# A change to a kernel

A Trainium2 kernel in raw Bass. Each change is traced through the code before it is run; then its result is given, and at the end why.

## The inputs

From the reference program:

~~~python
D_MODEL = 1024
BATCH = 1
SEQ = 256
DEPTH = 2
N_HEADS = 16
N_KV_GROUPS = 2
HEADS_PER_GROUP = N_HEADS // N_KV_GROUPS
HEAD_DIM = 64
N_KV_PARTS = 6
N_BRANCH = 3
L_CMP = 32
STRIDE_CMP = 16
L_SLC = 64
N_SEL = 16
WINDOW = 512
Q_CHUNK = 64
CONV_WIDTH = 31
FFN_HIDDEN = -(-(8 * D_MODEL) // (3 * 256)) * 256
EPS = 1e-6
NEG = -1e30
FORCE = 1e9
DEPTH_2 = 1
N_MEM = 256
D_MIX = D_MODEL
ML_HEADS = 4
ML_DH = D_MIX // 2 // ML_HEADS
ML_W = ML_HEADS * ML_DH
ML_CHUNK = 64
CONV_W = 4
FX_HEADS = 8
FX_DH = (D_MIX - ML_W) // FX_HEADS
FX_W = FX_HEADS * FX_DH
Q_BLOCK = 128
X_HEADS = 4
X_DH = D_MODEL // X_HEADS
D_FF = 4 * D_MODEL
IN_SIZES = (2 * ML_W, ML_W, ML_W, ML_HEADS, ML_HEADS, FX_W, FX_W, FX_W, FX_HEADS)
IN_COLS = 4 * ML_W + 2 * ML_HEADS + 3 * FX_W + FX_HEADS
_drawn_inputs = setup_inputs
def setup_inputs(seed=0):
    out = dict(first_inputs(seed))
    for name, value in second_inputs(seed + 1).items():
        if name != "x":
            out[name + "_2"] = value
    return out
def setup_inputs(seed=0):
    import zlib
    import numpy as np
    out = dict(_drawn_inputs(seed))
    spreads = {}
    factors = {'a_ln_b': 3.12,
     'cmp_pos_k': 8.0,
     'b_norm': 4.921,
     'ml_conv_b_2': 8.0,
     'ml_b_i_2': 64.0,
     'ml_b_f_2': 34.936,
     'fx_b_f_2': 26.168,
     'ln_x_2': 5.077,
     'ln_mem_2': 3.583}
    for name, (base, spread) in spreads.items():
        noise = np.random.default_rng([zlib.crc32(name.encode()), seed]).standard_normal(out[name].shape)
        drawn = base * np.exp(spread * noise) if base else spread * noise
        out[name] = __import__('jax').numpy.asarray(drawn.astype(out[name].dtype))
    for name, factor in factors.items():
        out[name] = (out[name] * factor).astype(out[name].dtype)
    return out
~~~

## The kernel

This version passes the check below. Parts that the changes do not touch are left out, as marked.

~~~python
from contextlib import ExitStack
import concourse.bass as bass
from concourse import mybir
F32 = mybir.dt.float32
F32R = mybir.dt.float32r
ACT = mybir.ActivationFunctionType
ALU = mybir.AluOpType
AX = mybir.AxisListType
P = 128
S, D = 256, 1024
TT = S // P
KT = D // P
EPS = 1e-6
NEG = -1e30
TAPS, TAPS2 = 31, 4
# ... lines 16 to 25 left out
SLOT = 2048
# ... lines 27 to 29 left out
VECS = [("a_norm", 8), ("a_pw1_b", 16), ("a_dw_b", 8), ("a_ln_g", 8), ("a_ln_b", 8),
        ("kv_norm", 8), ("b_norm", 8), ("ffn_norm", 16), ("final_norm", 8), ("ln1_2", 8),
        ("ml_conv_b_2", 8), ("ln_x_2", 8), ("ln_mem_2", 8), ("ln2_2", 8)]
CONV, FFN0, NSA, FFN1, MEM, MID, IN2, CROSS, FF, LAST = range(10)
def build_kernel(nc, a, out):
    col, n = {}, 0
    for name, rows in VECS:
        col[name] = n
# ... lines 38 to 40 left out
    with ctx:
# ... lines 42 to 45 left out
        def sem(name):
            return ctx.enter_context(nc.semaphore(name))
# ... lines 48 to 50 left out
        scaled = sb("scaled", [P, TT, D])
        xn_both = sb("xn", [P, 2, KT, S], F32R)
        xn = xn_both[:, 0, :, :], xn_both[:, 1, :, :]
# ... lines 54 to 56 left out
        PAD = TAPS - 1
# ... lines 58 to 64 left out
        ident = sb("ident", [P, P])
        ones = sb("ones", [P, P])
        mean_w = sb("mean_w", [P, P])
        vecT = sb("vecT", [P, P])
# ... lines 69 to 75 left out
        eps_col = sb("eps_col", [P, 1])
        posT = sb("posT", [P, 2, 32])
        soft = sb("soft", [P, 3, 800])
        softf = soft[:, :, :].rearrange("p a b -> p (a b)")
        pt = sb("pt", [P, 2, 1024])
        ptf = pt[:, :, :].rearrange("p a b -> p (a b)")
        ssq = sb("ssq", [P, 20])
        msq = sb("msq", [P, 20])
        root_diag = sb("root_diag", [P, TT, P])
        rstd = sb("rstd", [P, 20])
# ... lines 86 to 101 left out
        bank = [ctx.enter_context(nc.psum_tensor(f"bank{i}", [P, 512], F32)) for i in range(8)]
# ... lines 103 to 113 left out
        vecs = ptf[:, 0:P]
        taps = vf[0:TAPS + TAPS2, 0:D]
# ... lines 116 to 165 left out
        vecs_loaded = sem("vecs_loaded")
        taps_loaded = sem("taps_loaded")
        pos_loaded = sem("pos_loaded")
        vecs_loaded_pool = sem("vecs_loaded_pool")
# ... lines 170 to 191 left out
        consts_built = sem("consts_built")
        bias_built = sem("bias_built")
        h_ready = sem("h_ready")
        ss_ready = sem("ss_ready")
        ms_ready = sem("ms_ready")
        rstd_ready = sem("rstd_ready")
        root_diag_ready = sem("root_diag_ready")
# ... lines 199 to 203 left out
        turned = sem("turned")
        xn_ready = sem("xn_ready")
        acc_done = sem("acc_done")
        out_ready = sem("out_ready")
        pre_turned = sem("pre_turned")
        pre_copied = sem("pre_copied")
# ... lines 210 to 215 stand in the diff
        conv_out = sem("conv_out")
        bias_loaded = sem("bias_loaded")
        bias_added = sem("bias_added")
        tiles_summed = sem("tiles_summed")
        offset_ready = sem("offset_ready")
# ... lines 221 to 282 left out
        chunks, chunk_of, freed, is_split, used_cols = [], {}, [], [], []
        def chunk(stage, parts, by=None, to_split=True, cols=SLOT):
            chunk_of.setdefault(stage, []).append(len(chunks))
            used_cols.append(cols)
            chunks.append(parts)
            freed.append(by or (slots_used, 1 + sum(sm is slots_used for sm, _ in freed)))
            is_split.append(to_split)
        def kn(s, n, k=KT):
            return s[:, 0:k * n].rearrange("p (k n) -> p k n", n=n)
        def by_rows(w):
            return w.rearrange("(k p) n -> p k n", p=P)
        def wide(stage, w, start, width, by=None):
            chunk(stage, [(lambda s: kn(s, width), by_rows(w)[:, :, start:start + width])], by,
                  cols=KT * width)
        def pair(stage, w, start, other, by):
            chunk(stage, [(lambda s, b=b: kn(s, 256)[:, :, P * b:P * b + P], by_rows(w)[:, :, c:c + P])
                          for b, c in enumerate((start, other))], by)
        def half_rows(stage, w, start, by):
            for k in range(2):
                chunk(stage, [(lambda s: kn(s, 512, 4), by_rows(w)[:, 4 * k:4 * k + 4, start:start + 512])],
                      by if k else None)
        def tall(stage, w, k, acc, tiles):
            chunk(stage, [(lambda s: kn(s, D, 2), by_rows(w)[:, k:k + 2, :])],
                  (acc_done, acc) if k + 2 == tiles else None)
        def residual(stage, w, acc):
            for c in range(2):
# ... lines 309 to 316 stand in the diff
            for g in range(FC + 1):
                if g < FC:
                    for ft in (2 * g, 2 * g + 1):
                        pair(stage + "_in", w, P * ft, F + P * ft, (up_done, UP0[stage] + ft + 1))
                if g:
# ... lines 322 to 326 left out
        def phi_chunk(b, name):
            chunk("phi", [(lambda s, q=q: s[DH * q:DH * q + DH, 0:16 * DH].rearrange("p (m e) -> p m e", e=DH),
# ... lines 329 to 332 left out
        wide("gates", a["b_w_in"][0], D, 48, (q_done, 1))
# ... lines 334 to 347 left out
        chunk("rows", [(lambda s, n=n, m=m: kn(s, ROWS)[:, :, 32 * n:32 * n + m], by_rows(w_in2)[:, :, c0:c0 + m])
                       for n, (c0, m) in enumerate(((2048, 32), (2052, 32), (3592, 8)))], (in2_done, 12), cols=KT * ROWS)
# ... lines 350 to 370 left out
            def through(c):
                while at[0] <= min(c, len(chunks) - 1):
                    if is_split[at[0]]:
                        emit(at[0], nth[at[0]])
                    at[0] += 1
            return through
        stage_before = {FFN0: "pw2", NSA: "ffn0_out", FFN1: "b_out", MID: "ffn1_out", CROSS: "out2",
# ... lines 378 to 380 left out
        turning = [CONV, FFN0, NSA, FFN1, IN2, MEM, CROSS, FF]
        gains = {CONV: [("a_norm", 0)], FFN0: [("ffn_norm", 0)], NSA: [("kv_norm", 0), ("b_norm", 0)],
                 FFN1: [("ffn_norm", 8)], IN2: [("ln1_2", 0)], MEM: [("ln_mem_2", 0)],
                 CROSS: [("ln_x_2", 0)], FF: [("ln2_2", 0)]}
        xn_before, n = {}, 0
        for k in turning:
            xn_before[k] = n
            n += 4 * len(gains[k])
        h_order = [FFN0, NSA, FFN1, MID, IN2, CROSS, FF, LAST]
        residuals = [FFN0, NSA, FFN1, MID, CROSS, FF, LAST]
# ... lines 391 to 394 left out
        h_before, n = {}, 0
        for k in h_order:
            h_before[k] = n
            n += TT if k == IN2 else 2 * TT
        def h_part(k, t, c):
# ... lines 400 to 406 stand in the diff
            return 2 * t if k == FFN1 and c == 0 else 4 + 2 * t + c
        def tok(t):
            return slice(P * t, P * t + P)
        block = ctx.enter_context(nc.Block())
        vec_loads, tap_loads, pos_loads = [], [], []
        for name, rows in VECS:
            s = a[name]
# ... lines 414 to 425 stand in the diff
                sp.dma_start(h[:, t, :], a["x"][0].rearrange("(t p) n -> p t n", p=P)[:, t, :]
                             ).then_inc(x_loaded[t], 16)
            def shifted_copies(ft):
                n = CONV_PE.index(ft)
                slot = n % RING
                sp.wait_ge(u_stored[n], 16)
                if n == 0:
                    sp.wait_ge(quad_set, RING)
                if n >= RING:
                    sp.wait_ge(quad_done, n - RING + 1)
                for g in range(NQ):
                    w = SPAN - (g == NQ - 1)
# ... lines 438 to 444 stand in the diff
                if c == max(conv_at):
                    sp.wait_ge(quad_loaded[(len(CONV_PE) - 1) % RING], 16 * NQ * (len(CONV_PE) // RING))
                if c >= RAWS:
                    last = c - RAWS
                    if is_split[last]:
# ... lines 450 to 452 left out
                for place, src in parts:
                    sp.dma_start(place(raw[c % RAWS]), src).then_inc(raw_loaded[c % RAWS], 16)
            for t in range(TT):
                sp.wait_ge(out_ready, t + 1)
                sp.dma_start(out[0].rearrange("(t p) n -> p t n", p=P)[:, t, :],
                             scaled[:, t, :]).then_inc(out_stored, 16)
            sp.wait_ge(out_stored, 32)
        @block.gpsimd
        def _(pool):
            nc.gpsimd.memset(ident[:, :], 0.0).then_inc(pool_step, 1)
            nc.gpsimd.memset(nhalf[:, :], -0.5).then_inc(pool_step, 1)
            nc.gpsimd.memset(eps_col[:, :], EPS).then_inc(pool_step, 1)
            pool.wait_ge(pool_step, 3)
            nc.gpsimd.affine_select(out=ident[:, :], in_=ident[:, :], compare_op=ALU.not_equal, fill=1.0,
                                    base=0, pattern=[[-1, P]], channel_multiplier=1).then_inc(consts_built, 1)
            for dst, src in pool_loads:
                pool.dma_start(dst, src).then_inc(vecs_loaded_pool, 16)
            def root(k):
                for t in range(TT):
                    c = TT * k + t
                    pool.wait_ge(ss_ready, c + 1)
                    nc.gpsimd.tensor_scalar(msq[:, c:c + 1], ssq[:, c:c + 1], EPS, None,
                                            ALU.add).then_inc(ms_ready, 1)
# ... lines 476 to 482 stand in the diff
            nc.gpsimd.memset(valid[:, :], 1.0).then_inc(pool_step, 1)
            nc.gpsimd.memset(ones[:, :], 1.0).then_inc(pool_step, 1)
            nc.gpsimd.iota(dist8[:, 0:P], pattern=[[8, P]], base=0, channel_multiplier=-8,
                           allow_small_or_imprecise_dtypes=True).then_inc(pool_step, 1)
# ... lines 487 to 491 left out
            def mask(m, pattern, base, step):
                nc.gpsimd.affine_select(out=m, in_=m, compare_op=ALU.is_ge, fill=NEG, base=base,
                                        pattern=pattern, channel_multiplier=step).then_inc(consts_built, 1)
# ... lines 495 to 500 left out
            nc.gpsimd.affine_select(out=valid[:, :], in_=valid[:, :], compare_op=ALU.is_ge, fill=0.0,
                                    base=-31, pattern=[[0, 1]], channel_multiplier=1).then_inc(consts_built, 1)
            for n, ft in enumerate(CONV_PE):
                pool.wait_ge(glu_done, ft + 1)
                pool.dma_start(u_rows[ft], u[:, ft, :]).then_inc(u_stored[n], 16)
            root(FFN0)
            pool.wait_ge(h_ready, h_count(FFN0, 1))
            pool.wait_ge(consts_built, 9)
# ... lines 509 to 515 left out
            root(NSA)
# ... lines 517 to 521 left out
            for k in (FFN1, MEM, MID, IN2):
                root(k)
            pool.wait_ge(rstd_ready, TT * IN2 + TT)
            nc.gpsimd.tensor_tensor(rr[:, :], rstd[:, TT * MID:TT * MID + TT], rstd[:, TT * IN2:TT * IN2 + TT],
# ... lines 526 to 528 left out
                                    ALU.add).then_inc(ml_ms, 1)
            pool.wait_ge(ml_ms, 1)
            nc.gpsimd.tensor_tensor(den[:, 5, :], den[:, 4, :], nhalf[:, :], ALU.pow).then_inc(ml_rstd, 1)
            for k in (CROSS, FF, LAST):
                root(k)
# ... lines 534 to 541 stand in the diff
                if m >= SPLITS:
                    sc.wait_ge(*freed[of_split[m - SPLITS]])
                n = used_cols[c]
                nc.scalar.activation(split_slot[m % SPLITS][0][:, 0:n], raw[c % RAWS][:, 0:n],
                                     ACT.Copy).then_inc(split_hi, 1)
            through = splitter(split)
            def square(k, src, t, ready):
                sc.wait_ge(*ready)
                nc.scalar.activation(scaled[:, t, :], src[:, t, :], ACT.Square, scale=D ** -0.5,
                                     accum_out=ssq[:, TT * k + t:TT * k + t + 1]).then_inc(ss_ready, 1)
            def h_square(k, t):
                square(k, h, t, (h_ready, h_count(k, t)))
            def diagonals_of(k):
                before = diag_order.index(k) - 1
                if before >= 0:
                    last = diag_order[before]
                    sc.wait_ge(*((r_turned, r_order.index(last) + 1) if last in r_order else (turned, 4)))
                for t in range(TT):
                    if k == IN2:
                        sc.wait_ge(rr_ready, 1)
                        scale = rr[:, t:t + 1]
                    else:
                        sc.wait_ge(rstd_ready, TT * k + t + 1)
                        scale = rstd[:, TT * k + t:TT * k + t + 1]
                    nc.scalar.activation(root_diag[:, t, :], ident[:, :], ACT.Copy,
                                         scale=scale).then_inc(root_diag_ready, 1)
            def take_hi(k, which=0, ns=range(4)):
                name, off = gains[k][which]
                for n in ns:
                    if which == 0:
                        sc.wait_ge(turned, 4 * turning.index(k) + n + 1)
                    for kt in (2 * n, 2 * n + 1):
                        g = col[name] + off + kt
                        x = nc.scalar.activation(xn[0][:, kt, :], bank[n][:, S * (kt % 2):S * (kt % 2) + S], ACT.Copy,
                                                 scale=vecT[:, g:g + 1])
                    x.then_inc(xn_hi, 1)
            def boundary(k):
                last = last_before(added[k])
                through(last + (2 if k in (NSA, IN2) else 1))
                take_hi(k, ns=(0, 1))
                through(last + 2)
                h_square(added[k], 0)
# ... lines 584 to 594 stand in the diff
                sc.dma_start(dst, src).then_inc(pos_loaded, 16)
            sc.wait_ge(pre_copied, 1)
            take_hi(CONV)
            def conv_evac(n):
                ft = CONV_PE[n]
                sc.wait_ge(quad_done, n + 1)
                nc.scalar.activation(v[:, ft, :], bank[4 + n % 4][:, 0:S], ACT.Identity,
                                     bias=vecT[:, col["a_dw_b"] + ft:col["a_dw_b"] + ft + 1]
                                     ).then_inc(conv_out, 1)
            def square_about_pivot(j):
                sc.wait_ge(centred, j + 1)
                part = u[:, SQUARES[j], PAD:PAD + S]
                nc.scalar.activation(part, part, ACT.Square).then_inc(squared, 1)
            def small_loads():
                for b, name in enumerate(("phi_k_w2", "phi_v_w2")):
                    sc.dma_start(phi2[:, b, :], a[name]).then_inc(small_loaded, 16)
                sc.dma_start(gain_row[:, :], a["a_pw2_b"].broadcast_to([P, D])).then_inc(bias_loaded, 16)
                sc.wait_ge(pads_zero, 1)
                for b, (name, m) in enumerate((("fx_b_f_2", FXH), ("ml_b_f_2", MLH), ("ml_b_i_2", MLH))):
# ... lines 614 to 620 stand in the diff
                    small_loads()
# ... lines 622 to 628 stand in the diff
            nc.scalar.activation(msq[:, 18:19], eps_col[:, :], ACT.Sqrt)
            conv_evac(3)
            square_about_pivot(0)
            conv_evac(4)
            square_about_pivot(1)
            square_about_pivot(2)
            for t in range(TT):
                sc.wait_ge(quad_done, 6 + t)
                nc.scalar.activation(v[:, 7, tok(t)], bank[LAST_BANK[t]][:, tok(t)], ACT.Identity,
                                     bias=vecT[:, col["a_dw_b"] + 7:col["a_dw_b"] + 8]).then_inc(conv_out, 1)
            for t in range(TT):
                sc.wait_ge(centred, 4 + t)
                part = u[:, 7, PAD + P * t:PAD + P * t + P]
                nc.scalar.activation(part, part, ACT.Square).then_inc(squared, 1)
            sc.wait_ge(offset_ready, 1)
            nc.scalar.activation(offset, offset, ACT.Square).then_inc(offset_squared, 1)
            sc.wait_ge(var_ready, 1)
            nc.scalar.activation(ln_rstd, ln_rstd, ACT.Sqrt, bias=eps_col[:, :]).then_inc(std_ready, 1)
            nc.scalar.activation(msq[:, 17:18], eps_col[:, :], ACT.Silu)
            for t in range(TT):
                for ft in range(KT):
# ... lines 650 to 652 left out
                    nc.scalar.activation(v[:, ft, tok(t)], v[:, ft, tok(t)], ACT.Silu,
                                         bias=vecT[:, col["a_ln_b"] + ft:col["a_ln_b"] + ft + 1],
                                         scale=vecT[:, col["a_ln_g"] + ft:col["a_ln_g"] + ft + 1]
                                         ).then_inc(silu_ready, 1)
                    if first or ft % 2:
                        part = (slice(None), slice(ft if first else ft - 1, ft + 1), tok(t))
                        sc.wait_ge(silu_ready, n + 1)
                        nc.scalar.activation(xn[0][part], v[part], ACT.Copy).then_inc(silu_hi, 1)
            def ffn_act(which, between=None):
                stage = f"ffn{which}"
                def copy_gate(ft):
                    b = slice(S * (ft % 4), S * (ft % 4) + S)
                    sc.wait_ge(first_tile, WIDE0[stage] // 2 + ft + 1)
                    nc.scalar.activation(softf[:, b], bank[2 * (ft % 2)][:, 0:S], ACT.Copy).then_inc(half_copied, 1)
                def copy_up(ft):
                    b = slice(S * (ft % 4), S * (ft % 4) + S)
                    sc.wait_ge(up_done, UP0[stage] + ft + 1)
# ... lines 670 to 672 left out
                def silu(ft):
                    b = slice(S * (ft % 4), S * (ft % 4) + S)
                    sc.wait_ge(gate_scaled, FT * which + ft + 1)
                    nc.scalar.activation(softf[:, b], softf[:, b], ACT.Silu).then_inc(gate_act, 1)
                def hidden_hi(ft):
                    b = slice(S * (ft % 4), S * (ft % 4) + S)
                    sc.wait_ge(glu_done, UP0[stage] + ft + 1)
# ... lines 680 to 704 left out
            def nsa_exp(i):
                s = scores_of(i)
                sc.wait_ge(shifted, i + 1)
                for n, piece in enumerate(NSA_PIECES):
                    x = nc.scalar.activation(s[:, piece], s[:, piece], ACT.Exp, scale=-1.0,
                                             bias=nmax[:, i % 2, n:n + 1], accum_out=rsum[:, i % 2, n:n + 1])
# ... lines 711 to 760 left out
            def out_hi(pv, dst, src):
                sc.wait_ge(pv_done, pv)
                nc.scalar.activation(dst, src, ACT.Copy).then_inc(o_hi, 1)
# ... lines 764 to 780 left out
            sc.dma_start(gain_row[:, :], a["final_norm"].rearrange("(a n) -> a n", a=1)
                         .broadcast_to([P, D])).then_inc(gains_loaded, 16)
# ... lines 783 to 792 left out
            sc.dma_start(gain_row[:, :], a["ln_f_2"].rearrange("(a n) -> a n", a=1)
                         .broadcast_to([P, D])).then_inc(last_gain_loaded, 16)
# ... lines 795 to 826 left out
            def mlstm_exp(i):
# ... lines 828 to 830 left out
                nc.scalar.activation(w[:, S:3 * P], w[:, S:3 * P], ACT.Exp,
                                     bias=rcol[:, 1, i:i + 1]).then_inc(ml_exp, 1)
# ... lines 833 to 838 left out
            def fx_exp(i):
# ... lines 840 to 843 left out
                nc.scalar.activation(s[:, P:3 * P], s[:, P:3 * P], ACT.Exp, scale=-1.0,
                                     bias=nmax[:, i % 2, 1:2],
# ... lines 846 to 859 left out
            nc.scalar.activation(mlsq, num[:, :, 0:MLD], ACT.Square).then_inc(act_link, 1)
# ... lines 861 to 913 left out
            for g in range(D_FF // S):
                through(chunk_of["ff_in"][g] + 2)
                n = UP0["ff"] + g
                sc.wait_ge(up_done, n + 1)
# ... lines 918 to 923 left out
                sc.wait_ge(glu_done, n + 1)
# ... lines 925 to 932 left out
        def _(ve):
            links = [0]
            def link(x):
                links[0] += 1
                x.then_inc(dve_link, 1)
                ve.wait_ge(dve_link, links[0])
# ... lines 939 to 945 left out
            def take(k, which=0, ns=range(4)):
                name, off = gains[k][which]
                for n in ns:
                    ve.wait_ge(xn_hi, xn_before[k] + 4 * which + n + 1)
                    for kt in (2 * n, 2 * n + 1):
                        g = col[name] + off + kt
                        x = nc.vector.scalar_tensor_tensor(
                            out=xn[1][:, kt, :], in0=bank[n][:, S * (kt % 2):S * (kt % 2) + S],
                            scalar=vecT[:, g:g + 1], in1=xn[0][:, kt, :].bitcast(F32),
                            op0=ALU.mult, op1=ALU.subtract)
                    x.then_inc(xn_ready, 1)
            def add(k, t, c, scale=None):
                ve.wait_ge(acc_done, 4 * residuals.index(k) + ends(k).index((t, c)) + 1)
# ... lines 959 to 965 left out
            def boundary(k, of=None):
                a = added[k]
                last, scale = last_before(a), None
                if of is None:
# ... lines 970 to 972 left out
                    take(k, ns=(0, 1))
# ... lines 974 to 976 left out
                else:
                    scale = rstd[:, TT * of:TT * of + TT]
# ... lines 979 to 982 left out
                    take(k, ns=(0, 1))
                    add(a, 1, 1, scale)
                take(k, ns=(2, 3))
                through(last + 3)
            def copy_rows(k):
                ve.wait_ge(r_turned, r_order.index(k) + 1)
                link(nc.vector.tensor_copy(rows_r, bank[7][:, 0:S]))
            def by_rows_r(dst, src, f):
                return nc.vector.tensor_tensor(dst, src, rows_r.unsqueeze(1).broadcast_to([P, f, S]), ALU.mult)
            nc.vector.memset(gate_bias[:, :], 0.0).then_inc(pads_zero, 1)
# ... lines 993 to 1007 stand in the diff
                    out=u[:, ft, PAD:PAD + S], in0=bank[ft % 4][:, 0:S], scalar=vecT[:, b:b + 1],
# ... lines 1009 to 1014 stand in the diff
            ve.wait_ge(pre_copied, 2)
            for g in range(NQ):
                q = slice(QUAD * g, QUAD * g + QUAD)
                x = nc.vector.tensor_copy(quad_one[q, :], ident[q, q])
            link(x)
            ve.wait_ge(quad_taps_turned, 1)
            link(nc.vector.tensor_copy(quad_taps[:, :, :, :].rearrange("p a f j -> p (a f j)"),
                                       bank[7][:, 0:NQ * KT * ROUNDS]))
            link(nc.vector.memset(quad_taps[P - QUAD:P, :, :, ROUNDS - 1:ROUNDS], 0.0))
# ... lines 1024 to 1040 left out
            ve.wait_ge(glu_done, 2)
            taps_done, tap_done = 0, {}
            for j in range(TAPS):
                if j in glu_at:
                    glu_pw1(glu_at[j])
                    quad_weights(glu_at[j] - 2)
                    if glu_at[j] == 3:
                        ve.wait_ge(pre_turned, 3)
                        nc.vector.tensor_copy(posT[:, :, :].rearrange("p b l -> p (b l)"),
                                              bank[6][:, 0:64]).then_inc(pre_copied, 1)
# ... lines 1051 to 1056 left out
                for ft in CONV_DVE:
                    tap, dst, src = tapT[:, ft, j:j + 1], v[:, ft, :], u[:, ft, j:j + S]
                    b = col["a_dw_b"] + ft
                    if j == 0:
                        ve.wait_ge(glu_done, ft + 1)
# ... lines 1062 to 1118 left out
            def silu_low(g, t):
                tiles = [slice(2 * g, 2 * g + 2)] if g or t else [slice(0, 1), slice(1, 2)]
                for fts in tiles:
                    part = (slice(None), fts, tok(t))
                    ve.wait_ge(silu_hi, NORMED[t][fts.stop - 1])
                    less_hi(xn[1][part], v[part], xn[0][part]).then_inc(silu_lo, 1)
# ... lines 1125 to 1149 left out
            def scale_memory():
                for t in range(TT):
                    ve.wait_ge(rstd_ready, TT * MEM + t + 1)
                    nc.vector.tensor_scalar(memraw[:, t, :], memraw[:, t, :], rstd[:, TT * MEM + t:TT * MEM + t + 1],
                                            None, ALU.mult).then_inc(mem_scaled, 1)
            def glu(which, between=None):
# ... lines 1156 to 1166 left out
                def hidden(ft):
# ... lines 1168 to 1170 left out
                    nc.vector.tensor_tensor(ptf[:, b], ptf[:, b], softf[:, b], ALU.mult).then_inc(glu_done, 1)
# ... lines 1172 to 1221 left out
            for t in range(TT):
                nc.vector.tensor_scalar(vtok[:, t, :, :].rearrange("p b c -> p (b c)"), bank[6][:, S * t:S * t + S],
                                        rstd[:, TT * NSA + t:TT * NSA + t + 1], None, ALU.mult).then_inc(kv_dve, 1)
# ... lines 1225 to 1230 left out
            ve.wait_ge(consts_built, 9)
# ... lines 1232 to 1237 left out
            def nsa_shift(i):
# ... lines 1239 to 1242 left out
                for n, piece in enumerate(NSA_PIECES):
                    t, branch = n // 2, n % 2
                    if t == 0:
                        src, bias = bank[i % 2][:, piece], biases[:, i, 0:P]
                    else:
                        src, bias = bank[2 + i % 2][:, S * branch:S * branch + S], biases[:, i, P:3 * P]
# ... lines 1249 to 1252 left out
            def nsa_inverse(i):
                ve.wait_ge(exp_done, i + 1)
                nc.vector.reciprocal(rcol[:, i % 2, 0:4], rsum[:, i % 2, 0:4]).then_inc(inverse_ready, 1)
# ... lines 1256 to 1269 left out
            def nsa_out(ft):
                ve.wait_ge(o_hi, ft + 1)
                less_hi(xn[1][:, ft, :], bank[6 + ft % 2][:, 0:S], xn[0][:, ft, :]).then_inc(o_ready, 1)
# ... lines 1273 to 1326 left out
            ve.wait_ge(turned, 4 * turning.index(IN2) + 4)
            for t in range(TT):
                ve.wait_ge(rstd_ready, TT * MID + t + 1)
# ... lines 1330 to 1335 left out
            for group in range(2):
# ... lines 1337 to 1347 left out
                for j in range(TAPS2):
                    for f in range(4):
                        ft = 4 * group + f
                        src = u[:, ft, PAD - TAPS2 + 1 + j:PAD - TAPS2 + 1 + j + S]
# ... lines 1352 to 1439 left out
            def ml_shifted(i):
                ve.wait_ge(ml_score, i + 1)
                ve.wait_ge(consts_built, 9)
# ... lines 1443 to 1516 left out
            for i in range(FXH):
# ... lines 1518 to 1522 left out
                if i == FXH - 1:
                    for t in range(TT):
                        ve.wait_ge(o_hi, HEADS // 2 + FXH // 2 + t)
                        less_hi(xn[1][:, 0:MLH, tok(t)], bank[2 * t][:, :].rearrange("p (h c) -> p h c", h=MLH),
                                xn[0][:, 0:MLH, tok(t)]).then_inc(ml_ready, 1)
# ... lines 1528 to 1538 left out
            ve.wait_ge(rstd_ready, TT * CROSS + TT)
            nc.vector.tensor_scalar(rx[:, :], rstd[:, TT * CROSS:TT * CROSS + TT], XSCALE, None, ALU.mult).then_inc(rx_ready, 1)
# ... lines 1541 to 1548 left out
            def x_out(i):
                ve.wait_ge(o_hi, HEADS // 2 + FXH // 2 + TT + i + 1)
                less_hi(xn[1][:, 2 * i:2 * i + 2, :].rearrange("p f t -> p (f t)"), bank[i][:, :],
                        xn[0][:, 2 * i:2 * i + 2, :].rearrange("p f t -> p (f t)")).then_inc(o_ready, 1)
# ... lines 1553 to 1567 left out
            ve.wait_ge(rstd_ready, TT * FF + TT)
            root_ff = rstd[:, TT * FF:TT * FF + TT]
            nc.vector.tensor_tensor(r2[:, :], root_ff, root_ff, ALU.mult)
            for g in range(D_FF // S):
# ... lines 1572 to 1583 left out
                x.then_inc(glu_done, 1)
                f = (slice(None), slice(2 * (g % 2), 2 * (g % 2) + 2))
# ... lines 1586 to 1592 left out
            for t in range(TT):
                ve.wait_ge(rstd_ready, TT * LAST + t + 1)
                nc.vector.scalar_tensor_tensor(out=scaled[:, t, :], in0=h[:, t, :],
                                               scalar=rstd[:, TT * LAST + t:TT * LAST + t + 1], in1=gain_row[:, :],
                                               op0=ALU.mult, op1=ALU.mult).then_inc(out_ready, 1)
        @block.tensor
        def _(te):
            mm = nc.tensor.matmul
            turn_of = [0]
            def weights(stage, n, k, unsplit=False):
                c = chunk_of[stage][n]
                assert c == turn_of[0]
                turn_of[0] += 1
                if not is_split[c]:
                    te.wait_ge(raw_loaded[c % RAWS], loads_through(c))
                    return c, raw[c % RAWS]
                te.wait_ge(*lo_count(c))
                return c, [kn(s, used_cols[c] // k, k) for s in split_slot[nth[c] % SPLITS]]
            def used(c, x):
                x.then_inc(freed[c][0], 1)
            def mm3(dst, left, right, start, stop):
                mm(dst, left[0], right[0], start=start, stop=False)
                mm(dst, left[0], right[1], start=False, stop=False)
                return mm(dst, left[1], right[0], start=False, stop=stop)
# ... lines 1617 to 1633 stand in the diff
                    for kt in range(KT):
                        x = nc.tensor.transpose(bank[kt // 2][:, S * (kt % 2) + P * t:S * (kt % 2) + P * t + P],
                                                memraw[:, t, P * kt:P * kt + P], ident[:, :])
                        if t == TT - 1 and kt % 2:
                            x.then_inc(turned, 1)
            def turn_half(k, half):
                for t in range(TT):
                    te.wait_ge(h_ready, h_part(added[k], t, half))
                    for kt in range(4 * half, 4 * half + 4):
                        x = nc.tensor.transpose(bank[kt // 2][:, S * (kt % 2) + P * t:S * (kt % 2) + P * t + P],
                                                h[:, t, P * kt:P * kt + P], ident[:, :])
                        if t == TT - 1 and kt % 2:
                            x.then_inc(turned, 1)
            def scale_rows(k):
                te.wait_ge(root_diag_ready, TT * diag_order.index(k) + TT)
                for t in range(TT):
                    x = mm(bank[7][:, P * t:P * t + P], ones[:, :], root_diag[:, t, :], start=True, stop=True)
                x.then_inc(r_turned, 1)
            def first_pair(k, stage, b):
                c, w = weights(stage, 0, KT)
                for half in range(2):
                    for j in range(2):
                        for kt in range(4 * half, 4 * half + 4):
                            if j == 0 and kt % 2 == 0:
                                te.wait_ge(xn_ready, xn_before[k] + kt // 2 + 1)
                            x = mm3(bank[(b, 7)[j]][:, S * j:S * j + S], part(w, ALL, kt, slice(P * j, P * j + P)),
                                    part(xn, ALL, kt, ALL), kt == 0, kt == KT - 1)
                        if half == j == 0:
                            turn_half(k, 1)
                used(c, x)
            def features(dst, w, c0, ready=None):
                for kt in range(KT):
                    if ready is not None and kt % 2 == 0:
                        te.wait_ge(xn_ready, ready + kt // 2 + 1)
# ... lines 1668 to 1670 left out
            def both_halves(b, w, c0, kts=range(KT), ready=None):
                whole = bank[b][:, :].rearrange("p (e t) -> p e t", e=2)
                for kt in kts:
                    if ready is not None and kt % 2 == 0:
                        te.wait_ge(xn_ready, ready + kt // 2 + 1)
# ... lines 1676 to 1689 left out
            def first_wide_pair(k, stage):
# ... lines 1691 to 1694 left out
                both_halves(0, w, 0, range(4, KT), xn_before[k]).then_inc(first_tile, 1)
                used(c, both_halves(1, w, P, range(4, KT)))
            def tokens(dst, w, cols, t, k0=0, k1=KT, ready=None, left=None):
                for kt in range(k0, k1):
                    if ready:
                        te.wait_ge(*ready(kt))
# ... lines 1701 to 1704 left out
            def feature_pair(stage, n, b, before=None, ready=None):
                c, w = weights(stage, n, KT)
                if before:
                    te.wait_ge(*before)
                for j in range(2):
                    x = features(bank[b][:, S * j:S * j + S], w, P * j, ready if j == 0 else None)
                used(c, x)
# ... lines 1712 to 1720 left out
            def first_quarter(t, c, w):
                te.wait_ge(shifted, HEADS)
                x = tokens(bank[acc_bank(FFN1, t, 0)][:, :], w, ALL, t, 0, 4, ready=lambda kt: (o_ready, kt + 1))
                if t:
                    used(c, x)
            def residual_product(stage, following, ready=None, heads_in=None):
                for col_half in range(2):
                    for half in range(2):
                        if stage == "b_out" and col_half == half == 0:
                            continue
                        c, w = weights(stage, 2 * col_half + half, 4)
                        for t in range(TT):
                            dst = bank[acc_bank(following, t, col_half)][:, :]
                            x = tokens(dst, w, ALL, t, 4 * half, 4 * half + 4,
                                       ready=ready if col_half == 0 and t == 0 else None,
# ... lines 1736 to 1738 left out
                        if half == 0:
                            used(c, x)
                            if col_half:
                                turn_half(following, 0)
            def down(stage, g, count, ready, following):
                c, w = weights(stage, g, 2)
                te.wait_ge(ffa_ready, ready)
                for t, half in ends(added.get(following, LAST)):
                    if following and 2 * g + 2 == count and t == half == 1:
                        turn_half(following, 0)
                    for q in range(2):
                        kt = 2 * g + q
                        x = mm3(bank[4 + 2 * t + half][:, :], part(ffa, ALL, kt % 4, tok(t)),
                                part(w, ALL, q, slice(512 * half, 512 * half + 512)),
                                kt == 0, kt == count - 1)
                    if kt == count - 1:
                        x.then_inc(acc_done, 1)
# ... lines 1756 to 1767 stand in the diff
                    x = nc.tensor.transpose(bank[5][:, m * k:m * k + m], taps[:, P * k:P * k + P], ident[0:m, 0:m])
                x.then_inc(pre_turned, 1)
            def turn_positions():
                te.wait_ge(pos_loaded, 16 * len(pos_loads))
                for b in range(2):
                    x = nc.tensor.transpose(bank[6][:, 32 * b:32 * b + 32], pos[:, P * b:P * b + P], ident[0:32, 0:32])
                x.then_inc(pre_turned, 1)
            def turn_quads():
                te.wait_ge(pre_copied, 2)
                for q in range(NQ):
                    for g in range(NQ):
                        x = mm(bank[7][QUAD * g:QUAD * g + QUAD, KT * ROUNDS * q:KT * ROUNDS * q + KT * ROUNDS],
                               ident[:, QUAD * q:QUAD * q + QUAD], tapT[:, :, g:g + 4 * ROUNDS:4],
                               start=True, stop=True)
                x.then_inc(quad_taps_turned, 1)
            def conv(n):
                slot = n % RING
                te.wait_ge(quad_built, n + 1)
                if n == 2:
                    te.wait_ge(pre_copied, 3)
                te.wait_ge(quad_loaded[slot], 16 * NQ * (n // RING + 1))
                if n >= 4:
                    te.wait_ge(conv_out, n - 3)
                for j in range(ROUNDS):
                    for q in range(NQ):
                        x = mm(bank[4 + n % 4][QUAD * q:QUAD * q + QUAD, 0:S], quad_w[:, slot, q, j, :],
# ... lines 1794 to 1801 stand in the diff
                    turn_quads()
                if ft == 2:
                    turn_positions()
                if 4 <= ft < 7:
                    conv(ft - 4)
            def sum_over(b, tile, start, stop):
                return mm(bank[b][:, 0:S], mean_w[:, :], tile, start=start, stop=stop)
            te.wait_ge(consts_built, 9)
            te.wait_ge(glu_done, 5)
# ... lines 1811 to 1816 left out
            te.wait_ge(glu_done, KT)
# ... lines 1818 to 1823 left out
            for t in range(TT):
                for j in range(ROUNDS):
                    for q in range(NQ):
                        at = 4 * j + P * t
                        x = mm(bank[LAST_BANK[t]][QUAD * q:QUAD * q + QUAD, tok(t)], quad_w[:, 5 % RING, q, j, :],
# ... lines 1829 to 1919 left out
            te.wait_ge(xn_ready, xn_before[NSA] + 8)
# ... lines 1921 to 1969 left out
            def nsa_pv(p):
# ... lines 1971 to 1987 left out
                mm(bank[6 + p % 2][:, 0:S], cmp_v[j, g, :], cmp_t[j, g, :], start=False, stop=True).then_inc(pv_done, 2)
# ... lines 1989 to 2035 left out
            def mlstm_score(i):
# ... lines 2037 to 2041 left out
                mm(s[:, S:3 * P], v[:, 4 + i, P:S], v[:, i, P:S], start=True, stop=True).then_inc(ml_score, 1)
            def mlstm_pv(i):
# ... lines 2044 to 2049 left out
                mm(dst[:, MLV:2 * MLV], p[:, S:3 * P], mlv[:, 1, i, :], start=False, stop=True).then_inc(ml_num, 1)
# ... lines 2051 to 2209 left out
~~~

## The check

Each version is built for the chip and then run in the instruction-level simulator with its race detector on. The run must end, and the outputs must be finite and agree with the reference within bounds. A version can fail by a data race, a semaphore race, a deadlock, NaN or inf, wrong values, a read of memory that it has not written, or a refusal by the build. The simulator fills memory that was never written with NaN and refuses most reads of bytes that still belong to an earlier tile.

## Change 1, to the kernel above

~~~diff
--- before.py
+++ after.py
@@ -210,6 +210,8 @@
         up_done = sem("up_done")
         gate_act = sem("gate_act")
         first_tile = sem("first_tile")
+        x_scaled = sem("x_scaled")
+        first_root = sem("first_root")
         half_copied = sem("half_copied")
         bank_taken = sem("bank_taken")
         glu_done = sem("glu_done")
@@ -309,8 +311,13 @@
                 half_rows(stage, w, 512 * c, (acc_done, acc + 2 * c + 2))
         UP0 = {"pw1": 0, "ffn0": KT, "ffn1": KT + FT, "ff": KT + 2 * FT}
         WIDE0 = {"ffn0": 0, "ffn1": 2 * FT}
-        for c in range(KT):
+        for k in range(2):
+            chunk("pw1_first", [(lambda s, b=b: kn(s, 256, 4)[:, :, P * b:P * b + P],
+                                 by_rows(a["a_pw1_w"][0])[:, 4 * k:4 * k + 4, D * b:D * b + P]) for b in range(2)],
+                  (up_done, 1) if k else None, cols=1024)
+        for c in range(1, KT):
             pair("pw1", a["a_pw1_w"][0], P * c, D + P * c, (up_done, c + 1))
+        pw1_chunks = chunk_of["pw1_first"][1:] + chunk_of["pw1"]
         residual("pw2", a["a_pw2_w"][0], 0)
         def ffn_chunks(which, acc):
             stage, w, down = f"ffn{which}", a["ffn_w_in"][which], a["ffn_w_out"][which]
@@ -400,7 +407,7 @@
             return h_before[k] + ends(k).index((t, c)) + 1
         def h_count(k, t):
             return h_before[k] + t + 1 if k == IN2 else h_part(k, t, 1)
-        diag_order = [CONV, FFN0, NSA, FFN1, IN2]
+        diag_order = [FFN0, NSA, FFN1, IN2]
         r_order = [FFN0, NSA, FFN1, IN2]
         added = {FFN0: FFN0, NSA: NSA, FFN1: FFN1, IN2: MID, CROSS: CROSS, FF: FF}
         def acc_bank(k, t, c):
@@ -414,12 +421,14 @@
             vec_loads.append((vecs[col[name]:col[name] + rows, :],
                               s.rearrange("(k p) -> k p", p=P) if len(s.shape) == 1 else
                               s.rearrange("a (k p) -> (a k) p", p=P)))
-        tap_loads.append((taps[0:TAPS, :], a["a_dw_w"][0]))
+        for rows in (slice(0, 16), slice(16, TAPS)):
+            tap_loads.append((taps[rows, :], a["a_dw_w"][0][rows, :]))
         tap_loads.append((taps[TAPS:TAPS + TAPS2, :], a["ml_conv_w_2"][0]))
         for b, name in enumerate(("cmp_pos_k", "cmp_pos_v")):
             for g in range(2):
                 pos_loads.append((pos[:, P * b + DH * g:P * b + DH * g + DH], a[name]))
         pool_loads, act_loads = vec_loads[0:3], vec_loads[3:]
+        FIRST_VECS = sum(rows for _, rows in VECS[0:3])
         @block.sync
         def _(sp):
             for t in range(TT):
@@ -438,7 +447,7 @@
                     sp.dma_start(quad_u[QUAD * g:QUAD * g + QUAD, slot, :, 0:w],
                                  u_rows[ft].rearrange("(a c) x -> c a x", c=QUAD)[:, :, g:g + w]
                                  ).then_inc(quad_loaded[slot], 16)
-            conv_at = {8: [2], 9: [3], 10: [4], 11: [5], 12: [6, 7]}
+            conv_at = {9: [2], 10: [3], 11: [4], 12: [5], 13: [6, 7]}
             for c, parts in enumerate(chunks):
                 for ft in conv_at.get(c, []):
                     shifted_copies(ft)
@@ -476,7 +485,6 @@
                     pool.wait_ge(ms_ready, c + 1)
                     nc.gpsimd.tensor_tensor(rstd[:, c:c + 1], msq[:, c:c + 1], nhalf[:, 0:1],
                                             ALU.pow).then_inc(rstd_ready, 1)
-            root(CONV)
             nc.gpsimd.memset(mean_w[:, :], 1.0 / D).then_inc(pool_step, 1)
             nc.gpsimd.memset(causal[:, :], 0.0).then_inc(pool_step, 1)
             nc.gpsimd.memset(causalT[:, :], 0.0).then_inc(pool_step, 1)
@@ -534,8 +542,8 @@
         @block.scalar
         def _(sc):
             sc.wait_ge(pool_step, 3)
-            nc.scalar.activation(msq[:, 19:20], eps_col[:, :], ACT.Square)
-            for dst, src in act_loads:
+            nc.scalar.activation(msq[:, 19:20], eps_col[:, :], ACT.Sqrt)
+            for dst, src in act_loads[0:6]:
                 sc.dma_start(dst, src).then_inc(vecs_loaded, 16)
             def split(c, m):
                 sc.wait_ge(raw_loaded[c % RAWS], loads_through(c))
@@ -584,11 +592,15 @@
                 take_hi(k, ns=(2, 3))
                 h_square(added[k], 1)
                 through(last + 3)
-            sc.wait_ge(consts_built, 1)
             for t in range(TT):
                 square(CONV, h, t, (x_loaded[t], 16))
-            diagonals_of(CONV)
+                sc.wait_ge(ss_ready, TT * CONV + t + 1)
+                nc.scalar.activation(msq[:, TT * CONV + t:TT * CONV + t + 1], ssq[:, TT * CONV + t:TT * CONV + t + 1],
+                                     ACT.Sqrt, bias=eps_col[:, :]).then_inc(first_root, 1)
             through(0)
+            for dst, src in act_loads[6:]:
+                sc.dma_start(dst, src).then_inc(vecs_loaded, 16)
+            through(1)
             for dst, src in tap_loads:
                 sc.dma_start(dst, src).then_inc(taps_loaded, 16)
             for dst, src in pos_loads:
@@ -614,7 +626,7 @@
                     sc.dma_start(gate_bias[0:m, b:b + 1], a[name].rearrange("a n -> n a")).then_inc(small_loaded, 16)
                 sc.dma_start(gain_ml[:, :], a["ml_norm_2"].broadcast_to([P, MLH * MLD])).then_inc(gains_loaded, 16)
             for ft in range(KT):
-                through(chunk_of["pw1"][ft] + 2)
+                through(pw1_chunks[ft] + 2)
                 if ft >= 5:
                     conv_evac(ft - 5)
                 if ft == KT - 1:
@@ -622,7 +634,8 @@
                 sc.wait_ge(up_done, ft + 1)
                 if ft >= 4:
                     sc.wait_ge(glu_done, ft - 3)
-                nc.scalar.activation(softf[:, S * (ft % 4):S * (ft % 4) + S], bank[ft % 4][:, S:2 * S], ACT.Sigmoid,
+                nc.scalar.activation(softf[:, S * (ft % 4):S * (ft % 4) + S],
+                                     bank[ft % 4 if ft else 7][:, S:2 * S], ACT.Sigmoid,
                                      bias=vecT[:, col["a_pw1_b"] + 8 + ft:col["a_pw1_b"] + 9 + ft]
                                      ).then_inc(gate_act, 1)
             through(chunk_of["pw2"][2])
@@ -993,15 +1006,22 @@
             nc.vector.memset(u[:, :, 0:PAD], 0.0).then_inc(pads_zero, 1)
             for r in range(RING):
                 nc.vector.memset(quad_u[P - QUAD:P, r, :, SPAN - 1:SPAN], 0.0).then_inc(quad_set, 1)
+            for t in range(TT):
+                ve.wait_ge(first_root, t + 1)
+                nc.vector.reciprocal(rstd[:, TT * CONV + t:TT * CONV + t + 1],
+                                     msq[:, TT * CONV + t:TT * CONV + t + 1]).then_inc(rstd_ready, 1)
+                ve.wait_ge(rstd_ready, TT * CONV + t + 1)
+                nc.vector.tensor_scalar(scaled[:, t, :], h[:, t, :], rstd[:, TT * CONV + t:TT * CONV + t + 1], None,
+                                        ALU.mult).then_inc(x_scaled, 1)
             ve.wait_ge(pre_turned, 1)
-            nc.vector.tensor_copy(vecT[:, :], bank[4][:, 0:P]).then_inc(pre_copied, 1)
+            nc.vector.tensor_copy(vecT[:, 0:FIRST_VECS], bank[4][:, 0:FIRST_VECS]).then_inc(pre_copied, 1)
             ve.wait_ge(pre_copied, 1)
             through(0)
-            take(CONV)
-            both = vecT[:, col["ln1_2"]:col["ln1_2"] + KT]
-            nc.vector.tensor_tensor(both, both, vecT[:, col["final_norm"]:col["final_norm"] + KT], ALU.mult)
+            take(CONV, ns=(0, 1))
+            through(1)
+            take(CONV, ns=(2, 3))
             def glu_pw1(ft):
-                through(chunk_of["pw1"][ft] + 2)
+                through(pw1_chunks[ft] + 2)
                 ve.wait_ge(gate_act, ft + 1)
                 b = col["a_pw1_b"] + ft
                 nc.vector.scalar_tensor_tensor(
@@ -1009,6 +1029,9 @@
                     in1=softf[:, S * (ft % 4):S * (ft % 4) + S], op0=ALU.add, op1=ALU.mult).then_inc(glu_done, 1)
             glu_pw1(0)
             ve.wait_ge(pre_turned, 2)
+            link(nc.vector.tensor_copy(vecT[:, FIRST_VECS:P], bank[4][:, FIRST_VECS:P]))
+            both = vecT[:, col["ln1_2"]:col["ln1_2"] + KT]
+            nc.vector.tensor_tensor(both, both, vecT[:, col["final_norm"]:col["final_norm"] + KT], ALU.mult)
             nc.vector.tensor_copy(tapT[:, :, :].rearrange("p k c -> p (k c)"),
                                   bank[5][:, 0:KT * (TAPS + TAPS2)]).then_inc(pre_copied, 1)
             glu_pw1(1)
@@ -1617,17 +1640,6 @@
             def part(pair, *index):
                 return [x[index] for x in pair]
             ALL = slice(None)
-            def turn(k, src=h, between=None):
-                idx = turning.index(k)
-                for t in range(TT):
-                    if t and between:
-                        between()
-                    te.wait_ge(root_diag_ready, TT * diag_order.index(k) + t + 1)
-                    for kt in range(KT):
-                        x = mm(bank[kt // 2][:, S * (kt % 2) + P * t:S * (kt % 2) + P * t + P],
-                               src[:, t, P * kt:P * kt + P], root_diag[:, t, :], start=True, stop=True)
-                        if t == TT - 1 and kt % 2:
-                            x.then_inc(turned, 1)
             def turn_memory():
                 for t in range(TT):
                     te.wait_ge(mem_scaled, t + 1)
@@ -1756,12 +1768,33 @@
                 if 2 * g + 2 < count:
                     used(c, x)
             te.wait_ge(consts_built, 1)
-            def turn_vecs():
+            def turn_first_vecs():
+                te.wait_ge(vecs_loaded_pool, 16 * len(pool_loads))
+                nc.tensor.transpose(bank[4][:, 0:FIRST_VECS], vecs[0:FIRST_VECS, :],
+                                    ident[0:FIRST_VECS, 0:FIRST_VECS]).then_inc(pre_turned, 1)
+            def turn_rows(src, ready, between=None):
+                for t in range(TT):
+                    if t and between:
+                        between()
+                    te.wait_ge(ready, t + 1)
+                    for kt in range(KT):
+                        x = nc.tensor.transpose(bank[kt // 2][:, S * (kt % 2) + P * t:S * (kt % 2) + P * t + P],
+                                                src[:, t, P * kt:P * kt + P], ident[:, :])
+                        if t == TT - 1 and kt % 2:
+                            x.then_inc(turned, 1)
+            turn_rows(scaled, x_scaled, turn_first_vecs)
+            for half in range(2):
+                c, w = weights("pw1_first", half, 4)
+                for j in range(2):
+                    for kt in range(4 * half, 4 * half + 4):
+                        if j == 0 and kt % 2 == 0:
+                            te.wait_ge(xn_ready, xn_before[CONV] + kt // 2 + 1)
+                        x = mm3(bank[(0, 7)[j]][:, S * j:S * j + S], part(w, ALL, kt % 4, slice(P * j, P * j + P)),
+                                part(xn, ALL, kt, ALL), kt == 0, kt == KT - 1)
+                used(c, x)
+            def turn_taps():
                 te.wait_ge(vecs_loaded, 16 * len(act_loads))
-                te.wait_ge(vecs_loaded_pool, 16 * len(pool_loads))
-                nc.tensor.transpose(bank[4][:, 0:P], vecs, ident[:, :]).then_inc(pre_turned, 1)
-            turn(CONV, between=turn_vecs)
-            def turn_taps():
+                nc.tensor.transpose(bank[4][:, 0:P], vecs, ident[:, :])
                 te.wait_ge(taps_loaded, 16 * len(tap_loads))
                 m = TAPS + TAPS2
                 for k in range(KT):
@@ -1794,8 +1827,8 @@
                                quad_u[:, slot, q, 4 * j:4 * j + S], start=j == 0, stop=j == ROUNDS - 1)
                 x.then_inc(quad_done, 1)
             for ft in range(KT):
-                feature_pair("pw1", ft, ft % 4, (glu_done, ft - 3) if ft >= 4 else None,
-                             xn_before[CONV] if ft == 0 else None)
+                if ft:
+                    feature_pair("pw1", ft - 1, ft % 4, (glu_done, ft - 3) if ft >= 4 else None)
                 if ft == 0:
                     turn_taps()
                 if ft == 1:
~~~

### Trace

1. The hunks in order.
- Sems: `x_scaled` and `first_root` are added.
- Chunks: pw1 chunk 0 becomes two `pw1_first` chunks of 1024 columns, seven pairs follow, and `pw1_chunks` is formed.
- `diag_order` loses CONV.
- Loads: the taps load is cut into rows 0:16 and 16:31; `FIRST_VECS` is added.
- SP: the `conv_at` keys move up by one.
- Pool: `root(CONV)` is removed.
- ACT: the warm-up becomes Sqrt and only six vec loads are issued at first.
- ACT start: the `consts_built` wait and `diagonals_of(CONV)` go. A Sqrt into `msq` increments `first_root`. Splits and loads are re-ordered, and the gate for ft 0 reads bank 7.
- DVE: reciprocal into `rstd`, scaling of `h` into `scaled`, `vecT` copied in two parts, `take` in two parts.
- PE: `turn` is removed; `turn_rows`, `turn_first_vecs` and a two-half first product into banks 0 and 7 are added. The full vecs transpose moves into `turn_taps`.

2. Chunk bookkeeping. `weights` asserts `c == turn_of[0]`. PE takes `pw1_first` 0 and 1 (chunks 0, 1), then `feature_pair("pw1", ft - 1, ...)` for ft 1..7 takes chunks 2..8. The order matches. Chunk 0 is freed by `slots_used` and chunk 1 by `(up_done, 1)`. The pairs use `(up_done, c+1)`, 2..8, so `up_done` still totals 8 for pw1. `kn(s, used_cols[c] // k, k)` with 1024 // 4 = 256 matches `kn(s, 256, 4)`. `pw1_chunks` is [1..8], eight entries for ft 0..7.

3. Is the first split order stuck? ACT does `through(0)`, `through(1)`, then `take_hi(CONV)`, then `through(3)`. DVE does `through(0)`, takes n 0 and 1, `through(1)`, then takes n 2 and 3. PE's first half needs lo of chunk 0 and `xn_ready` 1 and 2, and its second half needs chunk 1 and `xn_ready` 3 and 4. All of these come before any wait on chunk 2 or 3. SPLITS and RAWS are in left-out lines; from the printed lines the chain runs forward as long as two split slots exist.

4. Vec loads. `vecs_loaded` receives 6 and then 5 loads, and `turn_taps` waits for 16·11. The row counts of `VECS` sum to 128, and the first three sum to 8+16+8 = 32 = `FIRST_VECS`. `turn_first_vecs` waits `vecs_loaded_pool` 48, and transposes [32,128] with `ident[0:32, 0:32]` into bank 4 columns 0:32. The early readers use columns 0..31: a_norm 0..7, a_pw1_b 8..23, a_dw_b 24..31. Later columns are copied under `link` after `pre_turned` 2, before the `final_norm` product and before `pre_copied` 2. The second write to bank 4 in `turn_taps` follows PE's wait for `xn_ready` 4. That signal comes after DVE waited `pre_copied` 1, so the first copy out of bank 4 has finished.

5. Bank 0 and bank 7. Could the product overwrite transposed x still being read? Bank 0 holds kt 0 and 1. Before its first matmul PE waits `xn_ready` 1, which DVE raises after reading bank 0, and DVE itself waited `xn_hi` for ACT's read. Bank 7 has no earlier printed user here. Its next writer is `turn_quads`, which waits `pre_copied` 2. DVE increments that after `glu_pw1(0)`, which waited `gate_act` 1, the read of bank 7 by ACT. The two groups sit in separate banks, each with its own start at kt 0, so neither clears the other's written-bits; the Trainium skill puts that clearing at one bank by quadrant.

6. `scaled`. ACT's square writes `scaled[:, t, :]`, then ACT waits `ss_ready` t+1 before the Sqrt that increments `first_root`. DVE waits `first_root` t+1 before the reciprocal, waits `rstd_ready` t+1, then writes `scaled`. PE waits `x_scaled` t+1. Each pair is closed by a wait. The reciprocal of sqrt(mean + EPS) matches the old pow(-0.5). `eps_col` is covered by ACT's `wait_ge(pool_step, 3)`.

7. Diagonals. Without CONV, `diag_order.index(FFN0)` is 0. `scale_rows(FFN0)` waits `root_diag_ready` 0+2, and ACT gives exactly two for FFN0. IN2 has index 3 and waits for 8; four stages times two give 8. Consistent.

8. The removed `root(CONV)`: which counts went with it? For each t it waited `ss_ready`, incremented `ms_ready` by one, waited `ms_ready`, and incremented `rstd_ready` by one. The DVE reciprocals replace the two `rstd_ready` increments. ACT's Sqrt increments `first_root`, and nothing in the added lines increments `ms_ready`.

9. How does the remaining `root` count? Its lines are `c = TT * k + t`, `pool.wait_ge(ss_ready, c + 1)`, a `tensor_scalar` with `.then_inc(ms_ready, 1)`, then `pool.wait_ge(ms_ready, c + 1)`. Before the change the pool called root for stages 0,1,2,3,4,5,6,7,8,9 in that order (FFN1, MEM, MID, IN2 being 3, 4, 5, 6). After each increment `ms_ready` was therefore exactly c+1. With CONV present: t=0 gives 1, t=1 gives 2, and FFN0 gives 3 and 4.

10. After the change, the first call is `root(FFN0)`, k=1, t=0, c=2. `ss_ready` needs 3, which is two CONV squares plus one FFN0 square, and ACT supplies it. The `tensor_scalar` raises `ms_ready` from 0 to 1. The next line is `pool.wait_ge(ms_ready, 3)`. The only printed producer is this same pool stream, which is stopped here. The value stays 1. A middle call (MEM t=0, c=8) would need 9 with 7 given, and the last call (LAST t=1, c=19) would need 20 with 18 given, so the shortfall is always two.

11. Could something else lift it? The diff shows every changed line and adds no `ms_ready` increment. In the old code root's own increments supplied every count; no printed line elsewhere raises the semaphore.

12. Consequence. `rstd_ready` stays at 2 from the CONV reciprocals. `diagonals_of` for FFN0 waits `rstd_ready` 3 on ACT, and the pool's later constants, NSA work and all later roots sit behind the wait. PE's `scale_rows(FFN0)` waits for diagonals that never come. The output DMAs wait `out_ready`, which follows from LAST, so the run cannot end.

13. Remaining places. The `conv_at` keys 9..13 follow the one-chunk shift, since chunk numbering grew by one. Three tap loads are counted by `len(tap_loads)`. `ident` for PE is covered by `te.wait_ge(consts_built, 1)`. The DVE operands for scaling and reciprocal are SBUF fp32. Nothing here fails earlier.

14. Weighing. The new PSUM and SBUF orderings close with waits. The certain fault is the counting of `ms_ready`: on every schedule the pool stops in the first call `root(FFN0)`, waiting for 3 with 1 present. The forecast is a hang.

Verdict before the run: it deadlocks (chance of passing: 3 in 100).

### Result

The version deadlocked.

~~~text
DeadlockException: Deadlock detected!
simulate(): machine quiescent with 26 timeline(s) still parked — deadlock:
  core 0 I-141: parked on SemWait { wait: SyncWait { sync_type: semaphore, id: 105, ant_name: Some("split_lo"), wait_mode: sem_ge_imm, wait_value: Some(17), wait_reg: None }, receive_overhead_ns: 0 }
  core 0 I-2618: parked on SemWait { wait: SyncWait { sync_type: semaphore, id: 165, ant_name: Some("half_copied"), wait_mode: sem_ge_imm, wait_value: Some(1), wait_reg: None }, receive_overhead_ns: 7 }
  core 0 I-5161: parked on SemWait { wait: SyncWait { sync_type: semaphore, id: 148, ant_name: Some("root_diag_ready"), wait_mode: sem_ge_imm, wait_value: Some(2), wait_reg: None }, receive_overhead_ns: 29 }
[cut]
~~~

## Trying a fix

Steps 8 to 12 found this fault. The printed `root_diag_ready` wait for 2 is `scale_rows(FFN0)` on the PE, behind the pool's unreachable `ms_ready` wait in `root(FFN0)`; the list is cut. The wait must discount the TT increments removed with CONV, for every stage.

~~~diff
--- before.py
+++ after.py
@@ -483,5 +483,5 @@
                     nc.gpsimd.tensor_scalar(msq[:, c:c + 1], ssq[:, c:c + 1], EPS, None,
                                             ALU.add).then_inc(ms_ready, 1)
-                    pool.wait_ge(ms_ready, c + 1)
+                    pool.wait_ge(ms_ready, c + 1 - TT)
                     nc.gpsimd.tensor_tensor(rstd[:, c:c + 1], msq[:, c:c + 1], nhalf[:, 0:1],
                                             ALU.pow).then_inc(rstd_ready, 1)
~~~

The pool alone increments `ms_ready`, once per call and tile from c = 2, so the waits become 1 to 18 and each still covers its own `tensor_scalar`. `rstd_ready` keeps its full count, since DVE supplies the first two. The remaining risk lies after FFN0: code the run had not reached, where the extra chunk moves the raw and split slots by one. Those counts are computed from the chunk list, so a pass is likely. Chance of passing: 88 in 100.

The patched version passed the check.

The pass confirms that the lowered threshold lets every later stage finish. The patch cures the count, adds no order and gives up no overlap and no part of the change; the printed lines show no second place to mend. The forecast's remark that the slot counts come from the chunk list rests partly on left-out lines, and the keys of `conv_at` are literals. The patched version was not run on a chip.

## Why change 1 failed

The rule is in the code: a threshold must be reachable from the increments that remain. Before the change `root(CONV)` supplied the first two, so `c + 1` was exact for each call in stage order. With `TT` subtracted, each wait again equals the increments made so far, and the add still comes before the `pow`. A chip would hang as well, since the wait is unsatisfiable; this was not run there.

The trace in hindsight. Steps 8 to 10 decided it, and they hold. In step 12, "the pool's later constants" goes too far: the printed `valid` and `ones` memsets and the `valid` mask stand before `root(FFN0)`, and any constants after it would be in left-out lines. Step 3 makes its conclusion conditional on the number of split slots, which is in left-out lines. The patched version, which keeps these hunks, settles that doubt and the orderings closed in steps 4 to 7, as far as the simulator checks them.

To carry over. When a change removes one call of a helper whose waits use an absolute index such as `c + 1`, recount each semaphore that the helper increments: a replacement must supply every one of them, or the threshold must drop by the missing amount.
